# A change to a kernel

A Trainium2 kernel in raw Bass. Each change is traced through the code before it is run; then its result is given, and at the end why.

## The inputs

From the reference program:

~~~python
D_MODEL = 2048
BATCH = 1
SEQ = 256
DEPTH = 1
CHUNK = 64
H_A = 8
DK_A = 128
DV_A = 128
D_A = H_A * DK_A
H_B = 8
DH_B = 128
D_B = H_B * DH_B
N_PAST_CHUNKS = 8
BAND = N_PAST_CHUNKS + 1
REL_FUTURE = CHUNK - 1
REL_PAST = 2 * CHUNK - 1
N_REL = REL_FUTURE + REL_PAST + 1
D_FF = -(-8 * D_MODEL // (3 * 256)) * 256
N_IN = 4 * D_A + 3 * D_B + 2 * D_MODEL
EPS = 1e-6
N_MIXERS = 3
EXPAND = 2
D_INNER = EXPAND * D_MODEL
CHUNK_2 = 128
A_GROUPS = 8
A_GROUP_DIM = D_INNER // A_GROUPS
B_GROUPS = 8
B_GROUP_DIM = D_INNER // B_GROUPS
POOL_WINDOWS = (2, 4, 8, 16)
C_GROUPS = len(POOL_WINDOWS)
C_GROUP_DIM = D_INNER // C_GROUPS
_drawn_inputs = setup_inputs
def setup_inputs(seed=0):
    out = dict(first_inputs(seed))
    for name, value in second_inputs(seed + 1).items():
        if name != "x":
            out[name + "_2"] = value
    return out
def setup_inputs(seed=0):
    import zlib
    import numpy as np
    out = dict(_drawn_inputs(seed))
    spreads = {}
    factors = {'b_gate': 8.0,
     'norm_mix': 5.113,
     'norm_ffn': 15.246,
     'hgrn_lb_logits': 2.679,
     'hgrn_out_gain': 7.382,
     'q_gain': 8.0,
     'k_gain': 8.0,
     'rel_bias': 22.373,
     'a_v_gain_2': 59.624,
     'a_norm_2': 8.0,
     'a_b_s_2': 8.0}
    for name, (base, spread) in spreads.items():
        noise = np.random.default_rng([zlib.crc32(name.encode()), seed]).standard_normal(out[name].shape)
        drawn = base * np.exp(spread * noise) if base else spread * noise
        out[name] = __import__('jax').numpy.asarray(drawn.astype(out[name].dtype))
    for name, factor in factors.items():
        out[name] = (out[name] * factor).astype(out[name].dtype)
    return out
~~~

## The kernel

This version passes the check below. Parts that the changes do not touch are left out, as marked.

~~~python
from contextlib import ExitStack
import concourse.bass as bass
from concourse import mybir
ALU = mybir.AluOpType
ACT = mybir.ActivationFunctionType
F32 = mybir.dt.float32
F32R = mybir.dt.float32r
AX_X = mybir.AxisListType.X
P = 128
T = 256
TB = T // P
D = 2048
DT = D // P
H = 8
# ... lines 15 to 27 left out
NB = 512
UK = 2
# ... lines 30 to 39 left out
class Segment:
    def __init__(self, weights, form, steps, rows, first, stride, operand):
        self.w, self.form, self.steps, self.units = weights, form, steps, rows // (UK * P)
        self.first, self.stride = first, stride
        self.operand = operand
        self.pair = 2 * self.units
        assert self.pair % RING == 0
    def place(self, j):
        return (j // 2, j % 2) if self.form == "D" else (j % self.units, j // self.units)
# ... lines 49 to 62 left out
def build(nc, x, w_in, b_gate, norm_mix, norm_ffn, lb_logits, out_gain, q_gain, k_gain, rel_bias,
# ... lines 64 to 66 left out
    with ctx:
# ... lines 68 to 91 left out
        q_a = qf[:, 0:H]
# ... lines 93 to 181 left out
        mx = ctx.enter_context(nc.psum_tensor("mx", [P, 4, NB], F32))
        turn_a, turn_b = mx[:, 2:4].rearrange("p a n -> p (a n)"), mx[:, 2:4].rearrange("p a (c t) -> p (a c) t", c=2)
        ext = nc.dram_tensor("ext", [H, EXT], F32, kind="Internal").ap()
        hankel = nc.dram_tensor("hankel", [H, P, T], F32, kind="Internal").ap()
        def sem(name):
            return ctx.enter_context(nc.semaphore(name))
# ... lines 188 to 257 left out
        p_ready = sem("p_ready")
        cross_copied = sem("cross_copied")
        v_ready = sem("v_ready")
        head_ready = sem("head_ready")
        pv_done = sem("pv_done")
        o_copied = sem("o_copied")
# ... lines 264 to 275 left out
        pn_ready = sem("pn_ready")
        pt_done = sem("pt_done")
        pt_copied = sem("pt_copied")
# ... lines 279 to 293 left out
        S = [
            Segment(w_in, "T", 2, D, (0, NB), 2 * NB, a_op),
            Segment(w_in, "N", 1, D, (2 * DM, 2 * DM + NB), 2 * NB, a_op),
            Segment(w_in, "D", 1, D, (6 * DM, 6 * DM + NB), 2 * NB, a_op),
            Segment(w_in, "N", 1, D, (3 * DM, 3 * DM + NB), 2 * NB, a_op),
            Segment(w_in, "N", 2, D, (4 * DM, 4 * DM + NB), 2 * NB, a_op),
# ... lines 300 to 311 left out
        for s in S:
            unit0.append(unit0[-1] + s.steps * s.pair)
# ... lines 314 to 325 left out
        def gate_block(i, b):
            return gates[:, bass.ds(i, 1), :, b * NB:(b + 1) * NB].rearrange("p a t n -> p (a t) n")
        def mixer_rows(h):
            return mx[:, h // 2, (h % 2) * T:(h % 2 + 1) * T]
# ... lines 330 to 357 left out
        def tiles_ahead(k, i, j):
            ends_soon = isinstance(i, int) and i == S[k].steps - 1 and j >= S[k].pair - RING
            n = (j + RING) % S[k].pair
            if k == Y_OUT and not ends_soon:
                return Y_OUT, n % S[k].units * UK, j % RING
# ... lines 363 to 367 left out
        def place_of(i, u):
            return (i * S[FFN_OUT].units + u) % PLACES
# ... lines 370 to 372 left out
        def after(k, i, units):
            return i * S[k].pair + (unit0[k] + units)
        block = ctx.enter_context(nc.Block())
        @block.sync
        def _(sp):
# ... lines 378 to 382 left out
            def load(k, i):
                s = S[k]
                for j in range(s.pair):
# ... lines 386 to 393 left out
                    src = s.w[u * UK * P:(u + 1) * UK * P, bass.ds(i * s.stride + c, NB)]
# ... lines 395 to 411 left out
        def _(pool):
# ... lines 413 to 437 left out
            pool.dma_start(hankel, bass.AP(ext.tensor, 0, [[EXT, H], [1, P], [1, T]])).then_inc(hankel_out, 16)
            def weigh(h, buf):
                pool.wait_ge(e_ready, h + 1)
                pool.tensor_copy(key_head[buf][:], keys[:, bass.ds(h, 1)].rearrange("p a t -> p (a t)")).then_inc(head_ready, 1)
                for l in range(LEVELS):
                    w = 1 << l
                    two = decay[buf][:, l].rearrange("p (b h j) -> p b h j", h=2, j=w)
                    qh = q_a[:, bass.ds(h, 1)].rearrange("p a (b h j) -> p (a b) h j", h=2, j=w)
                    kh = keys[:, bass.ds(h, 1)].rearrange("p a (b h j) -> p (a b) h j", h=2, j=w)
                    pool.tensor_tensor(two[:, :, 1, :], two[:, :, 1, :], qh[:, :, 1, :], ALU.mult)
                    last = pool.tensor_tensor(two[:, :, 0, :], two[:, :, 0, :], kh[:, :, 0, :], ALU.mult)
                last.then_inc(qk_ready, 1)
            def head_values(h, which):
                pool.wait_ge(pv_done, h + (H * which + 1))
                pool.tensor_copy(v_head[:], val[:, which, :, bass.ds(h * DH, DH)]).then_inc(v_ready, 1)
            pool.wait_ge(pre_ready, 2)
            weigh(0, 0)
            pool.wait_ge(bank_free[1], 1 + block0[IV] // 2 + 1)
            head_values(0, 0)
            pool.wait_ge(val_ready, 2)
            load_gate_rows(pool, 0)
            with pool.Fori(0, H // 2 - 1) as i:
                weigh(i * 2 + 1, 1)
                head_values(i * 2 + 1, 0)
                weigh(i * 2 + 2, 0)
                head_values(i * 2 + 2, 0)
            weigh(H - 1, 1)
            head_values(H - 1, 0)
            pool.wait_ge(sig_ready, 3)
            pool.tensor_tensor(keys[:], keys[:], g_a[:, 0], ALU.mult).then_inc(silu_ready, 1)
            pool.wait_ge(prod_done, 3 * H + 1)
            pool.wait_ge(hankel_out, 16)
            pool.wait_ge(val_ready, 2)
            def head_query(h):
                pool.wait_ge(s_done, h + 1)
                pool.wait_ge(qk_copied, 8)
                pool.tensor_copy(q_head[:], g_a[:, 1, bass.ds(h, 1)].rearrange("p a t -> p (a t)")).then_inc(head_ready, 1)
                pool.wait_ge(exp_done, h + 1)
                pool.dma_start(hank[:], hankel[bass.ds(h, 1)].rearrange("a p t -> p (a t)")).then_inc(hank_in, 16)
            head_query(0)
            with pool.Fori(1, H) as h:
                head_query(h)
                head_values(h + (-1), 1)
            head_values(H - 1, 1)
            pool.wait_ge(op_ready, op0[FFN_IN] + DT)
            pool.dma_start(ws_raw[:], a_w_s.rearrange("g p q -> p g q")).then_inc(ws_in, 16)
            pool.wait_ge(ws_turned, 1)
            pool.dma_start(bs_all[:].rearrange("p g n -> p (g n)"), a_b_s.partition_broadcast(P)).then_inc(bs_in, 16)
            pool.wait_ge(sums, 1)
            with pool.Fori(0, G) as g:
                pool.wait_ge(sv_done, g + 1)
                pool.tensor_copy(v_one[:], v_g[:, bass.ds(g, 1)].rearrange("p a b n -> p (a b) n")).then_inc(v_one_in, 1)
            pool.wait_ge(unit_used, unit0[Y_OUT])
            pool.dma_start(gain_fin[:, 0], final_norm.partition_broadcast(P)).then_inc(gain_in, 16)
        @block.scalar
        def _(act):
            own = Chain(act, act_self)
            def split(slot, use, used, tiles=None):
                act.wait_ge(raw_in[slot], use)
                if used is not None:
                    act.wait_ge(unit_used, used)
                if tiles is not None:
                    k, t, place = tiles
                    if k == FFN_OUT:
                        act.wait_ge(tile_hi, TURN_FF + (t + 1) // 4 + 1)
                    else:
                        act.wait_ge(y_ready, (t + 1) // 4 + 1)
                    act.activation(S[k].operand[0][:, place], (ff if k == FFN_OUT else y_all)[:, t:t + UK], ACT.Copy)
                act.activation(w_hi[:, slot], raw[:, slot], ACT.Copy).then_inc(hi_ready, 1)
            def ahead(k, i, j):
                n = unit0[k] + RING + j
                split(j % RING, i * (16 * S[k].pair // RING) + 16 * (n // RING + 1), after(k, i, j + 1), tiles_ahead(k, i, j))
            def step(k, i, evac, last=False, mid=None):
                s = S[k]
# ... lines 512 to 518 stand in the diff
                    if mid is not None:
                        mid(i, j)
            def run(k, evac, per=0, final=False, mid=None, begin=0, end=None):
                steps = (S[k].steps if end is None else end) - final
                if steps - begin == 1:
                    step(k, begin, evac, mid=mid)
                else:
                    with act.Fori(begin, steps) as i:
                        own.enter(i - begin if begin else i, per)
                        step(k, i, evac, mid=mid)
                        own.leave(steps - begin)
                if final:
                    step(k, steps, evac, last=True, mid=mid)
            def none(i, b):
                pass
            act.dma_start(vec_rows[0:DT, 0], norm_mix.rearrange("(r n) -> r n", n=P)).then_inc(gain_mix_in, 16)
            act.wait_ge(warm, 1)
            act.activation(small[:, 62:63], eps_c, ACT.Copy)
            act.wait_ge(vec_ready, 1)
            def x_hi(g):
                act.wait_ge(turned, g + 1)
                for m in (2 * g, 2 * g + 1):
                    ins = act.activation(a_hi[:, m], mx[:, g % 4, (m % 2) * T:(m % 2 + 1) * T], ACT.Copy, scale=col(GAIN_MIX + m))
                ins.then_inc(turned_out, 1)
            for g in range(0, RING, 2):
                x_hi(g)
                x_hi(g + 1)
                split(g, 16, None)
                split(g + 1, 16, None)
            act.sem_inc(o_copied, 1)
            act.sem_inc(exp_done, 1)
            def rms(dst, src, dim):
                return act.activation(dst, src, ACT.Sqrt, scale=1.0 / dim, bias=eps_c[0:dst.shape[0]])
            def x_squares(c):
                half = slice(c * D // 2, (c + 1) * D // 2)
                for b in range(TB):
                    own.link(act.activation(wide4[:, b * D // 2:(b + 1) * D // 2], x_tok[:, b, half], ACT.Square,
                                            accum_out=ssx2[:, b, c:c + 1]))
                act.sem_inc(x_squared, 1)
            def x_root(i, j):
                if j < 2:
                    x_hi(2 * j + 4)
                    x_hi(2 * j + 5)
                if j in (3, 4):
                    x_squares(j - 3)
                if j == 5:
                    act.wait_ge(x_summed, 1)
                    rms(rx, ssx, D).then_inc(x_rooted, 1)
                if j == 7:
                    act.wait_ge(lb_max, 1)
                    act.activation(lbw[:, 2:4], lbw[:, 2:4], ACT.Exp).then_inc(lb_exp, 1)
            def x_sums_hi(i, j):
                if j in X_SUMS:
                    n = X_SUMS.index(j)
                    act.wait_ge(sx_summed, n + 1)
                    act.activation(sx_hi[:, n], sx_sum[:], ACT.Copy).then_inc(sx_hi_ready, 1)
            run(QF, none, mid=x_root, end=1)
            run(QF, none, mid=x_sums_hi, begin=1)
            act.wait_ge(x_inverse, 1)
            def copied(k):
                for b in range(2):
                    act.wait_ge(bank_free[b], 1 + block0[k + 1] // 2)
            def decay_exp(h, buf):
                act.wait_ge(z_ready, h + 1)
                act.activation(decay[buf][:], decay[buf][:], ACT.Exp).then_inc(e_ready, 1)
            def hgrn_first(i, j):
                if j == 0:
                    copied(QF)
                    act.activation(wide[:], q_a, ACT.Sigmoid).then_inc(sig_ready, 1)
                if j == 1:
                    act.activation(f_a, f_a, ACT.Sigmoid).then_inc(sig_ready, 1)
                if j == 4:
                    act.wait_ge(pre_ready, 1)
                    act.activation(f_a, f_a, ACT.Ln).then_inc(ln_ready, 1)
                if j == 11:
                    decay_exp(0, 0)
            def double_ahead(k, i, j):
                u, half = (j + RING) // 2, j % 2
                if u in mixed(k, i) and half == 1:
                    n = mixed(k, i).index(u)
                    act.wait_ge(t_summed, pairs(k, i, n + 1))
                    ahead(k, i, j)
                    if not (isinstance(i, int) and pairs(k, i, n) == 0):
                        act.wait_ge(t_used, pairs(k, i, n))
                    act.activation(t_of(k)[1][:], t_of(k)[0][:], ACT.Copy).then_inc(t_hi_ready, 1)
                    if k == FFN_OUT:
                        act.wait_ge(sf_summed, sums_made(i, n))
                        act.activation(sf_hi[:], sf_sum[:], ACT.Copy).then_inc(sf_hi_ready, 1)
                else:
                    ahead(k, i, j)
            def parts(k, i):
                act.wait_ge(unit_used, after(k, i, last_unit(k, i) + 1))
                if not (isinstance(i, int) and dbl(k, i) == 0):
                    act.wait_ge(parts_read, dbl(k, i))
                act.activation(c_of(k)[:, 0], mx[:, 0], ACT.Copy)
                act.activation(c_of(k)[:, 1], mx[:, 1], ACT.Copy).then_inc(parts_copied, 1)
            def double_step(k, i, half_done, mid):
                for j in range(S[k].pair):
                    if j == last_unit(k, i):
                        parts(k, i)
                    double_ahead(k, i, j)
                    if j >= S[k].pair - 2 and half_done is not None:
                        half = j - (S[k].pair - 2)
                        act.wait_ge(bank_free[half], freed(k, i + 1))
                        half_done(i, half)
                    mid(i, j)
            def val_out(i, b):
                for t in range(TB):
                    ins = act.activation(val[:, 0, t, b * NB:(b + 1) * NB], gp[:, b, t], ACT.Copy, scale=rx[:, t:t + 1])
                ins.then_inc(bank_free[b], 1)
            def second_out(i, half):
                for t, c in enumerate(((0, 3), (2, 1))[half]):
                    ins = act.activation(val[:, 1, t, half * NB:(half + 1) * NB], cx_part[:, c], ACT.Copy, scale=rx[:, t:t + 1])
                own.link(ins)
                act.sem_inc(val_ready, 1)
                if half == 1:
                    act.sem_inc(parts_read, 1)
            def nothing_between(i, j):
                pass
            run(IV, val_out, mid=hgrn_first)
            double_step(AV, 0, second_out, nothing_between)
            def cross_copy(h):
# ... lines 641 to 655 stand in the diff
                ins.then_inc(qk_squared, 1)
            def qk_root(n):
                act.wait_ge(qk_summed, n + 1)
                rms(head_scale, head_scale, DH).then_inc(qk_rooted, 1)
            def qk_copy(n, r):
                act.wait_ge(qk_turned, 2 * n + r + 1)
                h0 = 4 * (n % 2) + 2 * r
                act.activation(g_a[:, 1 + n // 2, h0:h0 + 2].rearrange("p a t -> p (a t)"), mx[:, 2], ACT.Copy,
                               scale=(gq_c, vec[:, 1, K_GAIN:K_GAIN + 1])[n // 2]).then_inc(qk_copied, 1)
            def qk_norm(n, u):
                if n >= 0:
                    if u == 0:
                        qk_root(n)
                    if u in (4, 6):
                        qk_copy(n, u // 6)
            def qk_mid(i, j):
                hgrn(i + 1, j)
                qk_norm(2 * i + j // 8 - 1, j % 8)
            def g_out(i, b):
                for t in range(TB):
                    ins = act.activation(g_a[:, 0, 4 * b:4 * b + 4, t * P:(t + 1) * P],
                                         gp[:, b, t].rearrange("p (h d) -> p h d", d=DH), ACT.Copy, scale=rx[:, t:t + 1])
                ins.then_inc(bank_free[b], 1)
            run(G_IN, g_out, mid=hgrn)
            run(QK, qk_squares, mid=qk_mid, end=1)
            run(QK, qk_squares, mid=qk_mid, begin=1)
            def gate_sigmoid(i, half):
                act.activation(gate_block(i, half), gate_block(i, half), ACT.Sigmoid).then_inc(gates_ready, 1)
            def gates_before(i, half):
                act.wait_ge(bank_free[half], i + (block0[GATES] // 2 + 1))
                gate_sigmoid(i + (-1), half)
            def hgrn_end(i, j):
                hgrn(i + 3, j)
                if j < 8:
                    qk_norm(3, j)
                if j == 15:
                    act.wait_ge(prod_done, 3 * H + 1)
                    load_gate_rows(act, 1)
                    copied(QK)
                    act.wait_ge(o_copied, H + 1)
                    act.activation(wide[:], q_a, ACT.Square).then_inc(sq_ready, 1)
            def norms(i, j):
                if j == 0:
                    act.activation(keys[:], g_a[:, 0], ACT.Sigmoid).then_inc(sig_ready, 1)
                if j == 2:
                    act.wait_ge(ms_done, 1)
                    rms(head_sq, head_sq, DH).then_inc(rstd_ready, 1)
                if j in (0, 13):
                    gates_before(i, j // 13)
                if j == 11:
                    act.wait_ge(mixer_turned, 1)
                    for h in range(H):
                        ins = act.activation(ya_hi[:, h], mixer_rows(h), ACT.Copy, scale=vec[:, 1, OUT_GAIN + h:OUT_GAIN + h + 1])
                    ins.then_inc(op_hi, H)
                    act.wait_ge(mixer_ready, 1)
                    load_gate_rows(act, 2)
                if j == 14:
                    act.wait_ge(mixer_ready, 1)
                    load_gate_rows(act, 3)
            def rows_turned(h):
                act.wait_ge(pt_done, h + 1)
                act.activation(p_t[:], mx[:, 1, 0:3 * P], ACT.Copy).then_inc(pt_copied, 1)
            def attended(h):
                act.wait_ge(pv_done, h + (H + 2))
                act.activation(g_a[:, 1, h], mx[:, 3, T:2 * T], ACT.Copy).then_inc(o_copied, 1)
            def attention(i, j):
                h, u = (i - 2) * 4 + j // 4, j % 4
                if u == 0:
                    act.wait_ge(max_done, h + 1)
                    act.activation(p_n[:, 0:P], p_n[:, 0:P], ACT.Exp, bias=mneg[:, 0:1], accum_out=psum_[:, 0:1])
                    act.activation(p_n[:, P:3 * P], p_n[:, P:3 * P], ACT.Exp, bias=mneg[:, 1:2],
                                   accum_out=psum_[:, 1:2]).then_inc(exp_done, 1)
                if u == 1 and h >= 2:
                    attended(h - 2)
                if u == 1 and h >= 1:
                    rows_turned(h - 1)
                if u == 2 and h == H - 1:
                    attended(H - 2)
                    rows_turned(H - 1)
                if u == 3 and h == H - 1:
                    attended(H - 1)
# ... lines 737 to 743 left out
            act.wait_ge(o_copied, 2 * H + 1)
            for c in range(2):
                act.activation(a_hi[:, 4 * c:4 * c + 4], q_b[:, 4 * c:4 * c + 4], ACT.Copy).then_inc(op_hi, 4)
# ... lines 747 to 752 left out
            def merged_hi(n):
                act.wait_ge(tile_turned, TURN_M + n + 1)
                act.activation(m_hi[:, 4 * n:4 * n + 4], turn_b, ACT.Copy).then_inc(tile_hi, 1)
            def merged(i, j):
                n = 2 * i + j // S[PROJ_B].units - 1
                if j % S[PROJ_B].units == 1 and n >= 0:
# ... lines 759 to 761 left out
            def scaled_rows(k, i, b):
                act.wait_ge(bank_free[b], freed(k, i + 1))
                n = 2 * i + b
                for t in range(TB):
                    ins = act.activation(xs_tok[:, t], x_tok[:, t, n * NB:(n + 1) * NB], ACT.Copy, scale=rx[:, t:t + 1])
# ... lines 767 to 774 left out
            def stat_hi(n, turn, gain):
                act.wait_ge(tile_turned, turn + n + 1)
                for m in range(4):
                    ins = act.activation(a_hi[:, 4 * n + m], turn_b[:, m], ACT.Copy, scale=col(gain + 4 * n + m))
                if n:
                    act.wait_ge(op_ready, op0[FFN_IN if turn == TURN_H2 else V_IN] + 4 * n)
                    for m in range(UK):
                        ins = act.activation(a_two[:, m], turn_b[:, m], ACT.Copy, scale=col(gain + 4 * n + m))
                ins.then_inc(tile_hi, 1)
            def mixed_hi(n, turn):
                act.wait_ge(s_summed, n + (3 if turn == TURN_H3 else 0))
                act.activation(s_hi[:, n - 1], s_sum[:], ACT.Copy).then_inc(s_hi_ready, 1)
            def residual(k, turn, gain):
# ... lines 788 to 790 left out
                def mid(i, j):
                    units = S[k].units
                    n = 2 * i + j // units - 1
                    if k == OUT and (i, j) == (0, 1):
                        merged_hi(3)
                    if j % units == 1 and n >= 0:
                        squares(n)
                    if j % units == 2 and n >= 0:
                        stat_hi(n, turn, gain)
                    if j % units == 5 and n >= 1:
# ... lines 801 to 818 left out
            def ff_copy(i):
                act.wait_ge(tile_turned, i + (TURN_FF + 1))
                act.activation(ff[:, bass.ds(i * 4, 4)].rearrange("p a t -> p (a t)"), turn_a, ACT.Copy).then_inc(tile_hi, 1)
# ... lines 822 to 857 left out
            def v_first(i, j):
# ... lines 859 to 864 left out
                if j == 2:
                    act.wait_ge(ws_turned, 1)
                    act.activation(ws_t[:, 1].rearrange("p g n -> p (g n)"), mx[:, 0:2].rearrange("p a n -> p (a n)"),
                                   ACT.Copy).then_inc(ws_copied, 1)
            def v_out(i, half):
                dst = [v_g[:, bass.ds(i * 2 + half, 1), t].rearrange("p a n -> p (a n)") for t in range(TB)]
# ... lines 871 to 874 left out
                for t in range(TB):
                    ins = act.activation(wide4[:, t * NB:(t + 1) * NB], dst[t], ACT.Square,
                                         accum_out=ssv[:, t, bass.ds(i * 2 + half, 1)])
# ... lines 878 to 892 left out
            def sv_copy(g):
# ... lines 894 to 896 left out
                for c in range(4):
                    ins = act.activation(y_one[:, c], mx[:, c // 2, (c % 2) * T:(c % 2 + 1) * T], ACT.Copy,
                                         scale=vec[:, 0, bass.ds(g * 4 + (V_GAIN + c), 1)])
                ins.then_inc(sv_copied, 1)
            def w_copy(g):
                act.wait_ge(tile_turned, g + (TURN_Y + 1))
                act.activation(w_turned.rearrange("p a t -> p (a t)"), turn_a, ACT.Copy).then_inc(tile_hi, 1)
# ... lines 904 to 940 left out
            act.activation(x_tok[:, 1, LAST_A], x_tok[:, 1, LAST_A], ACT.Copy, scale=rf[:, 1:2]).then_inc(rows_a, 1)
        @block.vector
        def _(dve):
# ... lines 944 to 952 left out
            def ends(k, i, j):
                return k == OUT and (i, j) == (S[k].steps - 1, S[k].pair - 1)
            def step(k, i, evac, last=False, mid=None):
                s = S[k]
                for j in range(s.pair):
                    if not (last and j >= s.pair - RING):
# ... lines 959 to 962 left out
                    if j % s.units == s.units - 1 and not ends(k, i, j) and not (last and j == s.pair - 1):
                        b = j // s.units
# ... lines 965 to 968 left out
            def run(k, evac, per=0, final=False, mid=None, begin=0, end=None):
# ... lines 970 to 977 left out
                if final:
                    step(k, steps, evac, last=True, mid=mid)
# ... lines 980 to 988 left out
            def x_lo(g):
                dve.wait_ge(turned_out, g + 1)
                for m in (2 * g, 2 * g + 1):
                    ins = dve.scalar_tensor_tensor(out=a_lo[:, m], in0=mx[:, g % 4, (m % 2) * T:(m % 2 + 1) * T],
# ... lines 993 to 999 left out
            dve.sem_inc(p_ready, 1)
# ... lines 1001 to 1023 left out
            def x_inverse_(i, j):
# ... lines 1025 to 1045 left out
                if j == 9:
                    dve.wait_ge(x_spread, 1)
                    own.link(dve.tensor_copy(r_x[:, 0], mx[:, 2, 0:T]))
                    qf_out(i, 0)
            def qf_out(i, b):
                scaled(qf[:, bass.ds(i * 8 + 4 * b, 4)], b, r_x)
# ... lines 1052 to 1093 left out
            def sums_within(h):
                lf = f_a[:, bass.ds(h, 1)].rearrange("p a t -> p (a t)")
# ... lines 1096 to 1099 left out
            def scores(h, b):
                dve.wait_ge(prod_done, h * 3 + (b + 2))
                dve.wait_ge(pv_done, h + 1)
                part8 = mx[:, 0:2].rearrange("p a n -> p (a n)")
# ... lines 1104 to 1107 left out
                dve.tensor_tensor(dst[0:CHUNK, CHUNK:P], dst[0:CHUNK, CHUNK:P],
                                  part8[0:CHUNK, MASKED * P:MASKED * P + CHUNK], ALU.add).then_inc(p_ready, 1)
            def weight_sums(k, i, n, j):
                slots = (j % RING, (j + 1) % RING)
                for q, slot in enumerate(slots):
                    use = (unit0[k] + RING + j + q) // RING + 1
                    dve.wait_ge(raw_in[slot], i * (16 * S[k].pair // RING) + 16 * use)
# ... lines 1115 to 1140 left out
            def parts(k, i):
                dve.wait_ge(parts_copied, dbl(k, i) + 1)
                dve.wait_ge(t_used, pairs(k, i, len(mixed(k, i))))
                own.link(dve.tensor_tensor(c_of(k)[:, 2], mx[:, 2], c_of(k)[:, 0], ALU.add))
                own.link(dve.tensor_tensor(c_of(k)[:, 3], mx[:, 3], c_of(k)[:, 2], ALU.add))
                own.link(dve.tensor_tensor(c_of(k)[:, 2], c_of(k)[:, 2], c_of(k)[:, 1], ALU.add))
                dve.tensor_tensor(c_of(k)[:, 1], c_of(k)[:, 3], c_of(k)[:, 1], ALU.add).then_inc(parts_added, 1)
            def whole(k, i, half):
                for m in range(TB):
                    if m == 0:
                        dve.wait_ge(z_done, 2 * dbl(k, i) + (half + 1))
                    else:
                        dve.wait_ge(unit_used, after(k, i, S[k].pair - 1 + half))
# ... lines 1154 to 1166 left out
            def rows_whole(i, half):
                for m in range(TB):
                    if m == 0:
                        dve.wait_ge(z_done, 2 * dbl(FFN_OUT, i) + (half + 1))
                    else:
                        dve.wait_ge(unit_used, after(FFN_OUT, i, S[FFN_OUT].pair - 1 + half))
# ... lines 1173 to 1175 left out
            def double_step(k, i, head, mid):
                for j in range(S[k].pair):
# ... lines 1178 to 1184 left out
                    if j in (S[k].pair - 3, S[k].pair - 1 - sooner):
                        half = 0 if j == S[k].pair - 3 else 1
# ... lines 1187 to 1199 left out
            def hgrn_first(i, j):
# ... lines 1201 to 1209 left out
                if j == 5:
                    dve.tensor_tensor(q_a, q_a, wide[:], ALU.mult).then_inc(pre_ready, 1)
# ... lines 1212 to 1255 left out
            def norms(i, j):
# ... lines 1257 to 1259 left out
                if j == 3:
                    dve.wait_ge(rstd_ready, 1)
                    own.link(dve.reciprocal(head_sq, head_sq))
                    rows = q_a.rearrange("p a (t d) -> p (a t) d", d=DH)
                    own.link(dve.tensor_tensor(rows, rows, head_sq.unsqueeze(2).broadcast_to([P, TB * H, DH]), ALU.mult))
                if j == 5:
                    dve.wait_ge(silu_ready, 1)
                    dve.tensor_tensor(q_a, q_a, keys[:], ALU.mult).then_inc(mixer_ready, 1)
# ... lines 1268 to 1273 left out
            def attention(i, j):
                h, u = (i - 2) * 4 + j // 4, j % 4
                if u == 0:
                    dve.wait_ge(s_done, h + 2)
                    dve.wait_ge(hank_in, h * 16 + 16)
                    dve.tensor_tensor(p_n[:, 0:P], mx[:, 0, 0:P], bias_rows[:, P:T], ALU.add)
                    own.link(dve.tensor_tensor(p_n[:, P:3 * P], mx[:, 0, P:3 * P], bias_rows, ALU.add))
# ... lines 1281 to 1317 left out
            def merged(i, j):
                n = 2 * i + j // S[PROJ_B].units - 1
                if j % S[PROJ_B].units == 2 and n >= 0:
# ... lines 1321 to 1343 left out
            def residual(k, turn, gain):
# ... lines 1345 to 1350 left out
                def mid(i, j):
                    units = S[k].units
                    n = 2 * i + j // units - 1
                    if k == OUT and (i, j) == (0, 2):
                        merged_lo(3)
                    if j % units == 3 and n >= 0:
                        stat_lo(n, turn, gain)
                    if j % units == 6 and n >= 1:
# ... lines 1359 to 1436 left out
            def y_bias(g):
                dve.wait_ge(sv_copied, g + 1)
                four = y_one[:].rearrange("p a (b t) -> p (a b) t", b=TB)
                own.link(dve.tensor_tensor(four, four, bs_all[:, bass.ds(g, 1)].broadcast_to([P, 4 * TB, P]), ALU.add))
            def y_product(g):
                dve.wait_ge(tile_hi, g + (TURN_Y + 1))
                dve.tensor_tensor(y_all[:, bass.ds(g * 4, 4)], w_turned, y_one[:], ALU.mult).then_inc(y_ready, 1)
# ... lines 1444 to 1496 left out
            dve.wait_ge(unit_used, after(Y_OUT, 1, S[Y_OUT].pair))
# ... lines 1498 to 1502 left out
        def _(pe):
            def unit(k, i, j, rows=None):
                s = S[k]
                hi, lo = s.operand
                b, u, slot = j // s.units, j % s.units, j % RING
                pe.wait_ge(lo_ready, after(k, i, j + 1))
                for kk in range(UK):
                    t = u * UK + kk
                    first = u == 0 and kk == 0
                    last = u == s.units - 1 and kk == UK - 1
                    for m in range(4 if s.form == "T" else 2) if rows is None else rows:
                        for p, (wp, ap) in enumerate(((w_hi, hi), (w_hi, lo), (w_lo, hi))):
# ... lines 1515 to 1523 left out
                            ins = pe.matmul(out_, stat, mov, start=start, stop=last and p == 2, skip_group_check=True)
                if rows != (0,):
                    ins.then_inc(unit_used, 1)
                elif j == s.pair - 1:
                    ins.then_inc(first_rows, 1)
            def step(k, i, mid, end=None):
                s = S[k]
                for j in range(s.pair if end is None else end):
                    if j % s.units == 0:
                        b = j // s.units
                        pe.wait_ge(bank_free[b], i + (block0[k] // 2 + 1))
                    if k in OPS:
                        pe.wait_ge(op_ready, op0[k] + (j % s.units + 1) * UK)
# ... lines 1537 to 1547 left out
            def keep_warm(n):
                for _ in range(n):
                    pe.matmul(mx[:, 3, 0:P], ones[:], ones[:], start=True, stop=True, skip_group_check=True)
# ... lines 1551 to 1555 left out
            def turn_in(q):
                pe.wait_ge(x_in[q], 16 * TB)
                for g in (2 * q, 2 * q + 1):
                    if g >= 4:
                        pe.wait_ge(op_ready, 2 * (g - 3))
                    for b in range(TB):
                        for m in (2 * g, 2 * g + 1):
                            ins = pe.transpose(mx[:, g % 4, (m % 2) * T + b * P:(m % 2) * T + (b + 1) * P],
# ... lines 1564 to 1572 left out
            for credit in (prod_done, pv_done, s_done, sv_done):
# ... lines 1574 to 1583 left out
            def plain_pair(k, i, u, mid):
                end = S[k].units - 1
# ... lines 1586 to 1621 left out
            def mixed_pair(k, i, u, mid):
                n = mixed(k, i).index(u)
                first, last = n == 0, n == len(mixed(k, i)) - 1
                s0, s1 = 2 * u % RING, (2 * u + 1) % RING
                a11, a12, a22 = [operand(k, i, u, kk, m) for kk, m in ((0, 0), (1, 0), (1, 1))]
                if k == FFN_OUT:
                    s1_, s2_, s3_, s4_ = [[x_[:, q] for x_ in (sf_hi, sf_lo)] for q in range(4)]
                else:
                    s1_, s2_, s3_, s4_ = [[x_[:, MIXED.index(u), q] for x_ in ((sx_hi, sx_lo) if k == AV else (s_hi, s_lo))]
                                      for q in range(4)]
                wt = lambda slot, kk: [w_[:, slot, kk] for w_ in (w_hi, w_lo)]
                tt = lambda q: [w_[:, q] for w_ in t_of(k)[1:]]
                if first:
                    shared_banks(k, i)
                pe.wait_ge(lo_ready, after(k, i, 2 * u + 1))
                three(mx[:, 0], a11, wt(s0, 0), first, last)
                three(gp[:, 0, 0], a12, wt(s0, 1), False, False).then_inc(unit_used, 1)
                mid(i, 2 * u)
                pe.wait_ge(lo_ready, after(k, i, 2 * u + 2))
                if k == FFN_OUT:
                    pe.wait_ge(sf_ready, sums_made(i, n))
                three(mx[:, 1], s1_, wt(s1, 0), first, last)
                three(gp[:, 1, 0], s4_, wt(s1, 1), False, False).then_inc(unit_used, 1)
                pe.wait_ge(t_lo_ready, pairs(k, i, n + 1))
                three(mx[:, 3], s3_, tt(0), first, last)
                three(mx[:, 2], s2_, tt(1), first, last)
                three(gp[:, 0, 1], a22, tt(2), False, False).then_inc(t_used, 1)
                mid(i, 2 * u + 1)
            def double_step(k, i, mid):
                for u in range(S[k].units):
                    if k in OPS:
                        pe.wait_ge(op_ready, op0[k] + (u + 1) * UK)
                    (mixed_pair if u in mixed(k, i) else plain_pair)(k, i, u, mid)
            def x_spread_(i, j):
                if j == 0:
                    turn_in(1)
                if j == 1:
                    turn_vectors()
                if j in (2, 3):
                    turn_in(j)
                if j == 9:
                    pe.wait_ge(x_inverse, 1)
                    pe.matmul(mx[:, 2, 0:T], ones[:], scan[:], start=True, stop=True, skip_group_check=True).then_inc(x_spread, 1)
                if j == 6:
                    pe.wait_ge(vec_ready, 2)
            run(QF, mid=x_spread_, end=1)
            run(QF, begin=1)
            def nothing_between(i, j):
                pass
            run(IV)
            double_step(AV, 0, nothing_between)
            pe.wait_ge(parts_added, 1)
            def level_products(h, b, buf):
                tb = slice(b * P, (b + 1) * P)
                if b == 0:
                    pe.wait_ge(qk_ready, h + 1)
                pe.wait_ge(p_ready, h * 2 + (b + 1))
                part8 = mx[:, 0:2].rearrange("p a n -> p (a n)")
                pe.matmul(part8[:, 0:P], key_head[buf][:, tb], q_a[:, bass.ds(h, 1), tb].rearrange("p a t -> p (a t)"),
                          start=True, stop=True, skip_group_check=True)
                for l in range(MASKED - 1):
                    pe.matmul(part8[:, (l + 1) * P:(l + 2) * P], decay[buf][:, l, tb], decay[buf][:, l, tb],
                              start=True, stop=True, skip_group_check=True)
                c0 = b * P
                pe.matmul(part8[0:CHUNK, MASKED * P:MASKED * P + CHUNK], decay[buf][:, LEVELS - 2, c0:c0 + CHUNK],
                          decay[buf][:, LEVELS - 2, c0 + CHUNK:c0 + P], start=True, stop=True,
                          skip_group_check=True).then_inc(prod_done, 1)
            def values(h):
                pe.wait_ge(v_ready, h + 1)
                pe.wait_ge(o_copied, h + 1)
                pe.matmul(mx[:, 3, T:2 * T], v_head[:, 0], p_t[:, 0:T], start=True, stop=False, skip_group_check=True)
                pe.matmul(mx[:, 3, T + P:2 * T], v_head[:, 1], p_t[:, T:3 * P], start=False, stop=True,
                          skip_group_check=True).then_inc(pv_done, 1)
            def values_by_token(h):
                pe.wait_ge(v_ready, h + 1)
                pe.wait_ge(o_copied, h + 1)
                pe.matmul(mx[:, 3, T:T + P], p_t[:, 0:P], v_head[:, 0], start=True, stop=True, skip_group_check=True)
# ... lines 1699 to 1717 stand in the diff
                    pe.wait_ge(qk_copied, 2 * n + r)
                for h in range(2):
                    for t in range(TB):
                        ins = pe.transpose(mx[:, 2, h * T + t * P:h * T + (t + 1) * P],
                                           qk_tok[:, t, (2 * r + h) * DH:(2 * r + h + 1) * DH], ident[:])
                ins.then_inc(qk_turned, 1)
            def qk_norm(n, u):
                if n >= 0 and u in (4, 6):
                    qk_turn(n, u // 6)
            def qk_mid(i, j):
                hgrn(i + 1, j)
                qk_norm(2 * i + j // 8 - 1, j % 8)
            run(G_IN, mid=hgrn)
            run(QK, mid=qk_mid, end=1)
            run(QK, mid=qk_mid, begin=1)
            def hgrn_end(i, j):
                hgrn(i + 3, j)
                if j < 8:
                    qk_norm(3, j)
            def norms(i, j):
                if j == 10:
                    pe.wait_ge(mixer_ready, 1)
                    for h in range(H):
                        for t in range(TB):
                            ins = pe.transpose(mixer_rows(h)[:, t * P:(t + 1) * P], q_a[:, h, t * P:(t + 1) * P], ident[:])
# ... lines 1743 to 1748 stand in the diff
            def attended(h):
                pe.wait_ge(pt_copied, h + 1)
                values(h + H)
            def attention(i, j):
                h, u = (i - 2) * 4 + j // 4, j % 4
                if u == 0:
# ... lines 1755 to 1762 stand in the diff
                    pe.wait_ge(exp_done, h + 1)
                    kh = g_a[:, 2, bass.ds(h, 1)].rearrange("p a t -> p (a t)")
                    s_ = mx[:, 0]
# ... lines 1766 to 1774 stand in the diff
            run(GATES, mid=norms, begin=1, end=2)
            run(GATES, mid=attention, begin=2, end=3)
            run(GATES, mid=attention, begin=3)
            run(PROJ_A)
            def turn(src):
                for m in range(4):
                    for t in range(TB):
                        ins = pe.transpose(turn_b[:, m, t * P:(t + 1) * P], src(t, m), ident[:])
                ins.then_inc(tile_turned, 1)
            def turn_m(n):
                pe.wait_ge(evac_v, n + 1)
                if n:
                    pe.wait_ge(op_ready, op0[OUT] + 4 * n)
                turn(lambda t, m: gate_block(n // 2, n % 2)[:, t, m * P:(m + 1) * P])
            def merged(i, j):
                n = 2 * i + j // S[PROJ_B].units - 1
                if j % S[PROJ_B].units == 1 and n >= 0:
                    turn_m(n)
            run(PROJ_B, mid=merged, end=1)
            run(PROJ_B, mid=merged, begin=1)
            def turn_x(k, i, b, done):
                n = 2 * i + b
                pe.wait_ge(op_ready, done + 4 * n)
                if k == OUT:
                    pe.wait_ge(xs_ready, n + 1)
                else:
                    pe.wait_ge(xs_ready, n + 5)
                    pe.wait_ge(tile_hi, TURN_H3)
                turn(lambda t, m: xs_tok[:, t, m * P:(m + 1) * P])
            def turn_ff(i):
                pe.wait_ge(parts_added, dbl(FFN_IN, i + 1))
                pe.wait_ge(parts_read, dbl(FFN_IN, i + 1))
                turn(lambda t, m: ff_tok[:, t, m * P:(m + 1) * P])
            def turn_w(g):
                pe.wait_ge(parts_added, dbl(UG_IN, g + 1))
                pe.wait_ge(parts_read, dbl(UG_IN, g + 1))
                turn(lambda t, m: w_tok[:, t, m * P:(m + 1) * P])
            def mix(g):
                pe.wait_ge(ws_ready, 1)
                pe.wait_ge(v_one_in, g + 1)
                pe.wait_ge(parts_added, dbl(UG_IN, g + 1))
                for c in range(4):
                    for b in range(TB):
                        t0 = (c % 2) * T + b * P
                        ins = pe.matmul(mx[:, c // 2, t0:t0 + P], v_one[:, b, c * P:(c + 1) * P],
                                        ws_t[:, b, bass.ds(g, 1)].rearrange("p a n -> p (a n)"),
                                        start=True, stop=True, skip_group_check=True)
                ins.then_inc(sv_done, 1)
            def out_turn(i, j):
                if j == 1 and i == 0:
                    turn_m(3)
                if j == 2 and i == 1:
                    turn_x(OUT, 0, 1, op0[FFN_IN])
                if j == S[OUT].units + 2:
                    turn_x(OUT, i, 0, op0[FFN_IN])
            run(OUT, mid=out_turn, end=1)
            run(OUT, mid=out_turn, begin=1)
            def ffn_first(i, j):
                if j == 1:
                    turn_x(OUT, 1, 1, op0[FFN_IN])
            def ffn_turn(i, j):
                if j == 1:
                    turn_ff(i - 1)
            double_step(FFN_IN, 0, ffn_first)
            with pe.Fori(1, S[FFN_IN].steps - 1) as i:
                double_step(FFN_IN, i, ffn_turn)
            double_step(FFN_IN, S[FFN_IN].steps - 1, ffn_turn)
            def turn_rows(i, j):
                if j in (1, 5):
                    turn_x(FFN_OUT, i, j // 5, op0[V_IN])
            def fo_first(i, j):
# ... lines 1846 to 1851 left out
            def v_first(i, j):
                turn_rows(1, j)
                if j == 2:
                    pe.wait_ge(ws_in, 16)
                    for g in range(G):
                        ins = pe.transpose(mx[:, g // 4, (g % 4) * P:(g % 4 + 1) * P], ws_raw[:, g], ident[:])
# ... lines 1858 to 1878 left out
            step(Y_OUT, 1, None, end=S[Y_OUT].pair - RING)
            for m in range(TB):
                for j in range(S[Y_OUT].pair - RING, S[Y_OUT].pair):
# ... lines 1882 to 1901 left out
~~~

## The check

Each version is built for the chip and then run in the instruction-level simulator with its race detector on. The run must end, and the outputs must be finite and agree with the reference within bounds. A version can fail by a data race, a semaphore race, a deadlock, NaN or inf, wrong values, a read of memory that it has not written, or a refusal by the build. The simulator fills memory that was never written with NaN and refuses most reads of bytes that still belong to an earlier tile.

## Change 1, to the kernel above

~~~diff
--- before.py
+++ after.py
@@ -512,7 +512,7 @@
                 for j in range(s.pair):
                     if not (last and j >= s.pair - RING):
                         ahead(k, i, j)
-                    if j % s.units == s.units - 1:
+                    if j % s.units == s.units - 1 and not (last and j == s.pair - 1):
                         b = j // s.units
                         act.wait_ge(unit_used, after(k, i, j + 1))
                         evac(i, b)
@@ -641,15 +641,19 @@
                 act.wait_ge(prod_done, h * 3 + 4)
                 act.wait_ge(pv_done, h + 1)
                 act.activation(p_t[:, P:2 * P], mx[:, 3, 0:P], ACT.Copy).then_inc(cross_copied, 1)
+            def out_copy(h):
+                act.wait_ge(pv_done, h + 2)
+                act.activation(q_a[:, h], mx[:, 3, T:2 * T], ACT.Copy).then_inc(o_copied, 1)
             def hgrn(i, j):
                 h, u, b = i * 2 + j // 8, j % 8, j // 8
                 if u == 2 and h < H - 1:
                     decay_exp(h + 1, 1 - b)
                 if u == 5:
                     cross_copy(h)
-                if u == 7:
-                    act.wait_ge(pv_done, h + 2)
-                    act.activation(q_a[:, bass.ds(h, 1)].rearrange("p a t -> p (a t)"), mx[:, 3, T:2 * T], ACT.Copy).then_inc(o_copied, 1)
+                if u == 2 and h:
+                    out_copy(h - 1)
+                if u == 7 and h == H - 1:
+                    out_copy(h)
             def qk_squares(i, b):
                 for t in range(TB):
                     ins = act.activation(qk_tok[:, t], gp[:, b, t], ACT.Square, scale=rx[:, t:t + 1])
@@ -1699,19 +1703,23 @@
                 pe.matmul(mx[:, 3, T + P:2 * T], p_t[:, P:2 * P], v_head[:, 0], start=True, stop=False, skip_group_check=True)
                 pe.matmul(mx[:, 3, T + P:2 * T], p_t[:, 2 * P:3 * P], v_head[:, 1], start=False, stop=True,
                           skip_group_check=True).then_inc(pv_done, 1)
+            def values_of(h):
+                pe.wait_ge(p_ready, h * 2 + 3)
+                pe.wait_ge(cross_copied, h + 1)
+                values_by_token(h)
             def hgrn(i, j):
                 h, u, b = i * 2 + j // 8, j % 8, j // 8
                 if u == 1:
+                    if h:
+                        values_of(h - 1)
                     level_products(h, 0, b)
                 if u == 4:
                     level_products(h, 1, b)
                     pe.wait_ge(o_copied, h + 1)
                     pe.matmul(mx[:, 3, 0:P], decay[b][:, LEVELS - 1, 0:P], decay[b][:, LEVELS - 1, P:T], start=True,
                               stop=True, skip_group_check=True).then_inc(prod_done, 1)
-                if u == 7:
-                    pe.wait_ge(p_ready, h * 2 + 3)
-                    pe.wait_ge(cross_copied, h + 1)
-                    values_by_token(h)
+                if u == 7 and h == H - 1:
+                    values_of(h)
             def qk_turn(n, r):
                 pe.wait_ge(bank_free[n % 2], freed(QK, n // 2 + 1))
                 if n or r:
@@ -1743,6 +1751,8 @@
                     ins.then_inc(mixer_turned, 1)
             def turn_rows_of(h):
                 pe.wait_ge(pn_ready, h + 1)
+                if h:
+                    pe.wait_ge(pt_copied, h)
                 for c in range(3):
                     ins = pe.transpose(mx[:, 1, c * P:(c + 1) * P], p_n[:, c * P:(c + 1) * P], ident[:])
                 ins.then_inc(pt_done, 1)
@@ -1755,8 +1765,6 @@
                     if j == 0:
                         pe.wait_ge(qk_copied, 8)
                         pe.wait_ge(op_ready, op0[PROJ_A] + H)
-                    if h >= 2:
-                        attended(h - 2)
                     if h >= 1:
                         turn_rows_of(h - 1)
                     pe.wait_ge(head_ready, h + (H + 1))
@@ -1766,9 +1774,11 @@
                     pe.matmul(s_[:, 0:P], q_head[:, 0:P], kh[:, 0:P], start=True, stop=True, skip_group_check=True)
                     pe.matmul(s_[:, P:3 * P], q_head[:, P:T], kh, start=True, stop=True,
                               skip_group_check=True).then_inc(s_done, 1)
+                    if h >= 2:
+                        attended(h - 2)
                 if u == 2 and h == H - 1:
+                    turn_rows_of(H - 1)
                     attended(H - 2)
-                    turn_rows_of(H - 1)
                 if u == 3 and h == H - 1:
                     attended(H - 1)
             run(GATES, mid=hgrn_end, end=1)
~~~

### Trace

1. The hunks, in order.
 - ScalarE `step`: skips the wait and `evac` at `last and j == s.pair - 1`. Touches `unit_used` and possibly the gp banks.
 - ScalarE `hgrn`: the copy of `mx[:, 3, T:2T]` to `q_a[:, h]` moves from u==7 of head h to u==2 of head h+1. Only head 7 keeps u==7. Touches `pv_done`, `o_copied`.
 - TensorE `hgrn`: `values_by_token(h)` moves from u==7 to u==1 of head h+1, ahead of `level_products`. Touches `p_ready`, `cross_copied`, `v_ready`, `o_copied`, bank 3, `p_t`, `v_head`.
 - `turn_rows_of`: adds `wait_ge(pt_copied, h)` for h > 0. Touches bank 1.
 - `attention`: `attended(h - 2)` goes after the score matmuls. For h == 7, u == 2, the row turn goes before `attended(6)`.

2. Is h a Python number wherever `if h` and `q_a[:, h]` use it? G_IN passes i=0. QK runs as `end=1` and `begin=1` of two steps, giving hgrn arguments 1 and 2. GATES with `end=1` gives 3. With D = 2048, units are 8 and pair is 16, so h = 0..7, all integers. The `[P, 256]` slice matches the PSUM source, and ScalarE may read PSUM.

3. TensorE at u==1, head h, running `values_of(h-1)`. Initial credits are `p_ready` 1, `o_copied` 1, `prod_done` 1, `pv_done` 1.
 - h=1: `p_ready >= 3` is the credit plus scores(0,0) and scores(0,1). `cross_copied >= 1`, `v_ready >= 1` and `o_copied >= 1` hold after head 0's u==5 copy, pool's first copy and the credit.
 - h=4: `p_ready >= 9`, `cross_copied >= 4`, `v_ready >= 4`, `o_copied >= 4` (credit plus copies 0, 1, 2; copy 2 is issued at u==2 of head 3).
 - h=7, u==1 does head 6; u==7 then does head 7 with `p_ready >= 17`, `o_copied >= 8` (copy 6 came at u==2). Each value is met by exactly the intended increment, and `level_products(h,0)` already needed the same `p_ready` 2h+1.

4. Can `p_t` be overwritten while the delayed values matmuls read it? `scores(h, b)` has `wait_ge(pv_done, h + 1)`: credit plus values 0..h-1. `cross_copy(h)` has the same wait. At h=1 both need 2, reached when values(0) completes. Both writers are held, so the delay is covered by existing waits.

5. Can `v_head` be refilled early? Pool's `head_values(h, 0)` waits `pv_done >= h + 1`, the same completion. Does pool then block TensorE? Pool's order is weigh(h), head_values(h), weigh(h+1). TensorE at head h needs `v_ready >= h` and `qk_ready >= h + 1`, both ahead of head_values(h), which needs values(h-1). `weigh(h)` needs `e_ready` from ScalarE's u==2 of head h-1. No circle in the printed lines.

6. Bank 3 on ScalarE and TensorE. values(h-1) writes columns T..2T at u==1 after `cross_copied >= h`, so ScalarE's read of columns 0..P is over. `out_copy(h-1)` waits `pv_done >= h+1`, then reads. The next TensorE write is the cross matmul at u==4, behind `o_copied >= h + 1`. For h=1 that is 2: the credit plus out_copy(0). The Trainium skill's PSUM page asks for bank-level ordering between engines even at disjoint columns; each handover has it.

7. Can that u==4 wait hang? ScalarE at u==2 needs unit 2 used, `z_ready` for head h+1 and `pv_done >= h+1`. TensorE supplied the last at u==1 and reaches unit 2 before u==4. The VectorE lines making `z_ready` are left out; what they must wait on for the `decay[1-b]` buffer is head h-1's products, issued at its u==4, which did not move.

8. Who else touches `q_a[:, h-1]` at the late copy? Pool's weigh(h-1) reads it before `qk_ready`, and TensorE's products for h-1 precede values(h-1). At head 7 the u==7 copy precedes the `o_copied >= H + 1` wait and the Square of `q_a` in j==15: 1+8 = 9 matches. `decay_exp` in the same u==2 writes the other decay buffer, which values does not read.

9. Attention counts, TensorE, u==0. GATES i=2 gives h 0..3 and i=3 gives 4..7. The earlier order took `pt_copied >= h-1` from `attended(h-2)` before turning rows h-1. Now `turn_rows_of(h-1)` waits `pt_copied >= h-1` itself: h=2 needs 1, h=7 needs 6. Bank 1 therefore stays protected. At h=1 the argument is 0 and nothing earlier in attention wrote bank 1; the mixer rows are covered by the `op_ready` wait at j==0.

10. Could ScalarE overwrite `p_t` before values(h-2) runs, now that rows h-1 are turned first? ScalarE at u==1 does `attended(h-2)`, waiting `pv_done >= h+H`: at h=2, 10 = 1+8+1. Only then does `rows_turned(h-1)` write `p_t`. At h=7, u==2, ScalarE likewise does `attended(6)` (waits 16) and then `rows_turned(7)`. Closed by program order plus that completion wait.

11. Does the move starve pool? Scores(2) need head_query(2), which precedes head_values(1,1) and its wait `pv_done >= 10`. TensorE then runs attended(0), needing `v_ready >= 9` from iteration 1, and `o_copied >= 9`. Scores(3) need head_query(3), freed by attended(0). At the end attended(6) needs `v_ready >= 15`, whose copy waits `pv_done >= 15` = 9 plus attended 0..5; attended(5) is issued at u==0 of head 7. `turn_rows_of(7)` needs `pt_copied >= 7`, given at u==1. No cycle.

12. Did `s_done` carry an order for values(h-2)? Its printed users are VectorE reading bank 0 and rewriting `p_n`, and pool refilling `q_head`. The turn of rows h-1 still precedes the scores, so `p_n` is covered. `v_head` and `g_a[:, 1]` hang on `pv_done`. The accumulating pair in bank 3 is contiguous on TensorE, so its start bits survive.

13. The skipped evacuation acts only with `final`. VectorE's `step` already skips the same block, and an explicit `unit_used` wait stands outside `step`, in VectorE's tail. ScalarE's tail and its `evac` argument for that run are left out. If the argument is `none`, only a wait goes; nothing printed shows work or an ordering lost.

14. Weighing: the riskiest new access is the late values matmul reading `p_t` and `v_head` across the head boundary, closed by `dve.wait_ge(pv_done, h + 1)` and its twins on ScalarE and pool. The residue is the hidden final tail. The forecast is a pass.

Verdict before the run: it passes the check (chance of passing: 86 in 100).

### Result

The version passed the check. It also gave the right result on a Trainium2 chip.

## Why change 1 passed

A near version failed with a data race:

~~~text
PsumBankConflict: PSUM bank conflict (core 0): PE WRITE(mx) and the earlier Activation READ(mx) both use PSUM bank 5, partitions 0-31, and nothing orders them: the earlier instruction is Activation instruction #270 and engine PE is only synchronized with Activation instructions through #268.
Prior Instruction I-2939 : ACT Activation wait:S[pt_done]>=1 out=[dt.float32@p_t_102_set:[[384, 128], [1, 384]]] in=[dt.float32@mx_set+512:[[2048, 128], [1, 384]], 0, 1, 0] func=ActivationFunctionType.Copy  update:S[pt_copied]++1
[cut]
~~~

From that version to this one:

~~~diff
--- before.py
+++ after.py
@@ -1752,4 +1752,6 @@
             def turn_rows_of(h):
                 pe.wait_ge(pn_ready, h + 1)
+                if h:
+                    pe.wait_ge(pt_copied, h)
                 for c in range(3):
                     ins = pe.transpose(mx[:, 1, c * P:(c + 1) * P], p_n[:, c * P:(c + 1) * P], ident[:])
~~~

The easiest place to break was bank 1 of `mx` in attention. ScalarE's `rows_turned(h)` reads `mx[:, 1, 0:3 * P]` into `p_t`, and the next `turn_rows_of` overwrites those columns. In the kernel before the change, `attended(h - 2)` stood ahead of `turn_rows_of(h - 1)`. Its `pe.wait_ge(pt_copied, h + 1)`, which is `pt_copied >= h - 1` in the caller's h, ordered the overwrite after the copy. The change moves that call behind the score matmuls, so the order now comes from the added `if h:` / `pe.wait_ge(pt_copied, h)`. At caller h=2 it asks for 1, at h=7 for 6, and the last turn asks for 7.

The near version lacks only those two lines. Its message names the Activation copy waiting on `pt_done>=1`, reading `mx_set+512` and incrementing `pt_copied`, against a PE write to the same bank. The copy is `rows_turned(0)`; the write is likely the first transpose of `turn_rows_of(1)`. PE was synchronized only through Activation #268, while the copy is #270.

The deciding rule is in the message and in the Trainium skill's PSUM page: accesses by two engines to one bank and quadrant must be ordered. Delayed `values_by_token` stays safe through the `pv_done >= h + 1` waits in `scores`, `cross_copy` and `head_values`.

The trace in hindsight. The forecast was right. Step 9 decided it: it found that the moved `attended(h - 2)` used to bring the `pt_copied` wait, and that `turn_rows_of` now makes it itself, with 1 at h=2 and 6 at h=7. Step 11 adds 7 for the last turn. Step 10 closed the companion risk on `p_t` with `pv_done` 10 and 16, which recount as 1+8+1 and 1+8+7. Step 7 rested on the left-out lines behind `z_ready`, and step 13 on the left-out ScalarE tail. The pass settles both for the simulator, and the right result on the chip agrees.

To carry over. When a call that contains a semaphore wait is moved later on the TensorE queue, check whether a PSUM write it used to precede relied on that wait, and whether the same count is now awaited before that write.
